# A change to a kernel

A Trainium2 kernel in raw Bass. Each change is traced through the code before it is run; then its result is given, and at the end why.

## The inputs

From the reference program:

~~~python
D_MODEL = 1024
BATCH = 1
SEQ = 512
DEPTH = 1
MIX_WIDTH = D_MODEL
ATTN_WIDTH = D_MODEL // 2
GDN_WIDTH = MIX_WIDTH - ATTN_WIDTH
DIFF_HEAD_DIM = 128
DIFF_QK_DIM = DIFF_HEAD_DIM // 2
DIFF_HEADS = ATTN_WIDTH // DIFF_HEAD_DIM
ATTN_BLOCK = 128
GDN_HEAD_DIM = 128
GDN_HEADS = GDN_WIDTH // GDN_HEAD_DIM
CONV_WIDTH = 4
GDN_CHUNK = 64
IN_COLS = 3 * ATTN_WIDTH + 4 * GDN_WIDTH + 2 * GDN_HEADS
N_KEYS = 128
N_EXPERTS = N_KEYS * N_KEYS
PEER_HEADS = 8
PEER_TOPK = 16
PEER_KEY_DIM = 256
PEER_HALF = PEER_KEY_DIM // 2
PEER_BLOCK = 128
MOD_CHUNKS = 6
NORM_EPS = 1e-6
NEG_INF = -1e30
kernel_name = "hymba_diffattn_gdn_peer_layer"
_drawn_inputs = setup_inputs
def setup_inputs(seed: int = 0) -> dict:
    key = jax.random.key(seed)
    ks = jax.random.split(key, 24)
    D = D_MODEL
    def nrm(k, shape, scale):
        return jax.random.normal(k, shape, jnp.float32) * scale
    dt = jnp.exp(jax.random.uniform(ks[10], (DEPTH, GDN_HEADS), jnp.float32,
                                    minval=math.log(1e-3), maxval=math.log(1e-1)))
    return {
        "x": nrm(ks[0], (BATCH, SEQ, D), 1.0),
        "c": nrm(ks[1], (BATCH, D), 1.0),
        "w_mod": nrm(ks[2], (DEPTH, D, MOD_CHUNKS * D), 0.5 * D ** -0.5),
        "b_mod": nrm(ks[3], (DEPTH, MOD_CHUNKS * D), 0.01),
        "pre_mix_gain": 1.0 + nrm(ks[4], (DEPTH, D), 0.02),
        "post_mix_gain": 1.0 + nrm(ks[5], (DEPTH, D), 0.02),
        "pre_ffn_gain": 1.0 + nrm(ks[6], (DEPTH, D), 0.02),
        "post_ffn_gain": 1.0 + nrm(ks[7], (DEPTH, D), 0.02),
        "w_in": nrm(ks[8], (DEPTH, D, IN_COLS), D ** -0.5),
        "conv_w": nrm(ks[9], (DEPTH, CONV_WIDTH, 3 * GDN_WIDTH), CONV_WIDTH ** -0.5),
        "a_log": jnp.log(jax.random.uniform(ks[11], (DEPTH, GDN_HEADS), jnp.float32,
                                             minval=1.0, maxval=16.0)),
        "dt_bias": dt + jnp.log(-jnp.expm1(-dt)),
        "lambda_q1": nrm(ks[12], (DEPTH, DIFF_QK_DIM), 0.1),
        "lambda_k1": nrm(ks[13], (DEPTH, DIFF_QK_DIM), 0.1),
        "lambda_q2": nrm(ks[14], (DEPTH, DIFF_QK_DIM), 0.1),
        "lambda_k2": nrm(ks[15], (DEPTH, DIFF_QK_DIM), 0.1),
        "attn_norm_gain": 1.0 + nrm(ks[16], (DEPTH, DIFF_HEAD_DIM), 0.02),
        "gdn_norm_gain": 1.0 + nrm(ks[17], (DEPTH, GDN_HEAD_DIM), 0.02),
        "w_out": nrm(ks[18], (DEPTH, MIX_WIDTH, D), MIX_WIDTH ** -0.5),
        "w_query": nrm(ks[19], (DEPTH, D, PEER_HEADS * PEER_KEY_DIM), D ** -0.5),
        "sub_keys": nrm(ks[20], (DEPTH, PEER_HEADS, 2, N_KEYS, PEER_HALF), PEER_HALF ** -0.5),
        "expert_down": nrm(ks[21], (DEPTH, N_EXPERTS, D), D ** -0.5),
        "expert_up": nrm(ks[22], (DEPTH, N_EXPERTS, D), D ** -0.5),
    }
def setup_inputs(seed=0):
    import zlib
    import numpy as np
    out = dict(_drawn_inputs(seed))
    spreads = {}
    factors = {'post_ffn_gain': 8.0, 'lambda_q2': 4.591, 'gdn_norm_gain': 3.018}
    for name, (base, spread) in spreads.items():
        noise = np.random.default_rng([zlib.crc32(name.encode()), seed]).standard_normal(out[name].shape)
        drawn = base * np.exp(spread * noise) if base else spread * noise
        out[name] = __import__('jax').numpy.asarray(drawn.astype(out[name].dtype))
    for name, factor in factors.items():
        out[name] = (out[name] * factor).astype(out[name].dtype)
    return out
~~~

## The kernel

This version passes the check below. Parts that the changes do not touch are left out, as marked.

~~~python
import math
from contextlib import ExitStack
import concourse.bass as bass
from concourse import mybir
F32 = mybir.dt.float32
F32R = mybir.dt.float32r
BF16 = mybir.dt.bfloat16
I32 = mybir.dt.int32
U32 = mybir.dt.uint32
ALU = mybir.AluOpType
ACT = mybir.ActivationFunctionType
AX_X = mybir.AxisListType.X
P = 128
D = 1024
SEQ = 512
KD = D // P
NB = SEQ // P
H = 4
HD = 128
QK = 64
# ... lines 21 to 23 left out
EPS = 1e-6
# ... lines 25 to 31 left out
T_KQ, T_GDN, T_Z, T_OUT, T_QUERY = 8, 12, 24, 28, 36
SLOT0 = T_KQ + 1
N_MOD = 48
T_DOWN = 52
T_UP = T_DOWN + N_TILES
T_ALL = T_UP + N_TILES
RAW = 4
SPLIT = 2
AHEAD = RAW + 2
WSLOT = 4
BEST = (3, 25, 57, 89)
NG = NB - 1
TD = NG * P
ROWS = 8
PICKS = PH * TOPK
APICK = 8
MGROUP = 16
DOWN_BANK = (6, 7, 4, 5)
GATE_TILE = 116
GATE_BANK = (4, 0)
CELLS = N_TILES * P * TD
# ... lines 53 to 59 stand in the diff
FILLS, FILL_FROM = 24, 13
GDN_ORDER = (4, 5, 6, 7, 0, 1, 2, 3, 8, 9, 10, 11)
WARM = 11
WARM_QUERY = 6
FINISH = (3, 0, 1, 2)
def mod_order(m):
    half, r = divmod(m, 24)
    return (3 * half + r % 2, r // 2) if r < 16 else (3 * half + 2, r - 16)
def build(nc, x, c, mod_tiles, mod_bias_col, gain_cols, in_tiles,
          ba_w, conv_col, a_log, dt_bias, lambdas, head_gain_cols, out_tiles, query_tiles, keys_t,
          expert_tiles, out):
    act_dram = nc.dram_tensor("act_scratch", (N_TILES, P, SEQ), F32).ap()
    gate_flat = nc.dram_tensor("gate_scratch", (CELLS + NG * P * PICKS,), F32).ap()
    gate_dram = gate_flat[0:CELLS].rearrange("(n p t) -> n p t", n=N_TILES, p=P)
    block_l = nc.dram_tensor("block_l_scratch", (P, 256), F32).ap()
    block_t = nc.dram_tensor("block_t_scratch", (P, 512), F32).ap()
    x1_dram = nc.dram_tensor("x1_scratch", (NB, P, D), F32).ap()
    with ExitStack() as ctx:
        def sem(name):
            return ctx.enter_context(nc.semaphore(name))
# ... lines 80 to 93 left out
        small = at("small", [P, 64], F32)
# ... lines 95 to 106 left out
        xn = at("xn", [P, NB, D], F32)
# ... lines 108 to 115 left out
        xs2 = at("xs2", [P, NB, D], F32, cursor[0] - 4 * D * 4)
# ... lines 117 to 119 left out
        osq = at("osq", [P, NB * D], F32, kq)
# ... lines 121 to 132 left out
        bias = at("bias", [P, 2, 512], F32, t_base)
# ... lines 134 to 176 left out
            return act_hi[:, k, :] if k < 4 else act_lo[:, k - 4, :]
        def o_lo(k):
            return act_hi[:, k + 4, :] if k < 4 else act_lo[:, k, :]
        M_NOT_AFTER, M_NOT_U, M_U, M_FIRST, MT = 0, 1, 2, 3, 4
        def mask4(m):
            return masks[:, m, :].unsqueeze(1).to_broadcast([P, H, P])
        def by_head(ap):
            return ap.rearrange("p (h n) -> p h n", h=H)
        def side(ap, k, odd):
            return ap.rearrange("p (q two b) -> p q two b", two=2, b=2 << k)[:, :, odd, :]
        def odd_T(t):
            return LM[:, t, H * CJ:2 * H * CJ]
        conv_w = mrow[:, 0:48].rearrange("p (n j) -> p n j", n=12)
        hgain = mrow[:, 48:50]
        lam_in = mrow[:, 304:560]
        lam = mrow[:, 560:564]
        eps_t = small[:, 0:1]
        ssq = small[:, 4:8]
        rstd = small[:, 8:12]
# ... lines 196 to 201 stand in the diff
        L_STORED = 8 * 16
        L_LOADED = L_STORED + 16
        T_STORED = L_LOADED + 2 * 16
        T_LOADED = T_STORED + 8 * 16
        TT_LOADED = 16 + 4 * 16
        ROW_BANK = (2, 3, 4, 5)
        QK_BANK = (6, 7, 4, 5)
        VK_BANK = (2, 0, 6, 6)
        def g16(i):
            return gsm[:, 16 * i:16 * i + 16]
        g_last = gsm[:, 144:160]
        sums = gsm[:, 216:264]
        qk_sums = gsm[:, 248:280]
        cum, cum_last, k_sums, q_sums = (gsm[:, 216 + 16 * i:232 + 16 * i] for i in range(4))
        o_ms = gsm[:, 176:208]
        def heads(g0):
            return o_ms.rearrange("p (b g) -> p b g", b=NB)[:, :, g0:g0 + 4]
        alog4 = gsm[:, 208:212]
        dt4 = gsm[:, 212:216]
        bank = [ctx.enter_context(nc.psum_tensor(f"bank{i}", [P, 512], F32)) for i in range(8)]
        cursor[0] = phase
        S = at("S", [P, NB, 2 * PH, P], F32)
# ... lines 224 to 246 left out
        idx_cell = at("idx_cell", [P, NG, P], U32)
        merged = at("merged", [P, NG, P], F32)
# ... lines 249 to 268 left out
        tokcol = small[:, 60:64]
# ... lines 270 to 272 left out
        s_used = sem("split_used")
# ... lines 274 to 287 left out
        s_ssq = sem("sum_of_squares")
        s_msq = sem("mean_square")
        s_rt = sem("root")
# ... lines 291 to 293 left out
        s_xs1 = sem("x1_scaled")
# ... lines 295 to 367 left out
        s_x1 = [sem(f"x1_ready{b}") for b in range(NB)]
# ... lines 369 to 373 left out
        s_act = sem("gelu_done")
        s_ast = [sem(f"act_stored{i}") for i in range(2)]
        s_best = sem("topk_best")
        s_gexp = sem("topk_exp")
        s_zm = sem("zeros_made")
        s_zst = sem("gate_cells_zeroed")
        s_mrg = sem("merged_gates_ready")
        s_sct = [sem(f"gate_groups_scattered{i}") for i in range(2)]
        s_ain, AIN0 = s_modl[0:4], 16 * 6
        s_gin, GIN0 = s_modl[4:8], 16 * 6
        s_cf = sem("coef_ready")
        s_chi = sem("coef_hi")
        s_clo = sem("coef_lo")
        s_x1l = sem("x1_landed")
        s_idx = sem("sparse_picks_ready")
        s_asp = [sem(f"picked_acts_landed{i}") for i in range(2)]
        s_csp = sem("picked_coefs_ready")
        s_rowl = [sem(f"picked_row_pair_landed{i}") for i in range(ROWS // 2)]
        s_axpy = sem("picked_row_added")
# ... lines 393 to 399 stand in the diff
        s_out = sem("out_stored")
        def mod_slot(m):
            if m < 16:
                t = modr[:, m % 8, :]
            elif 36 <= m < 40:
                home = zs[:] if m < 38 else qkvT[:, 8:12, :]
                t = home.rearrange("p (a b) n -> p a (b n)", a=2)[:, m % 2, :]
            elif m < 40:
                t = modx[:, m % 4, :] if m % 8 < 4 else modr[:, m % 4, :]
            else:
                t = modf[:, m % 8, :]
            return t, s_modl[m % 8], 16 * (m // 8 + 1)
        def raw_wait(eng, n):
            eng.wait_ge(s_raw[n % RAW], 16 * (n // RAW + 1))
        l_flat = LT[:].rearrange("p t (h n) -> p (t h) n", h=H)
        t_flat = Tm[:].rearrange("p t (h n) -> p (t h) n", h=H)
        l_cells = block_l.rearrange("(b g) (k m) -> b k g m", b=8, k=16)
        t_cells = block_t[:, 0:256].rearrange("(b g) (m n) -> b m g n", b=8, m=16)
        tt_flat = TT[:].rearrange("p t (h n) -> p (t h) n", h=H)
# ... lines 419 to 421 left out
        def _(sp):
            dq = sp.dma_start
            dq(c_row[0:1, :], c.unsqueeze(0)).then_inc(s_crow, 16)
            for b in range(NB):
                dq(xn[:, b, :], x[b]).then_inc(s_x[b], 16)
            for dst, src in [(gaincol[:], gain_cols), (modbcol[:], mod_bias_col), (baw[:], ba_w)]:
                dq(dst, src).then_inc(s_c, 16)
            def load_mod(m):
                if m == 16:
                    sp.wait_ge(s_xT, KD)
                if 8 <= m < 40:
                    sp.wait_ge(s_modu, m - 7)
                dst, landed, _ = mod_slot(m)
                dq(dst, mod_tiles[m]).then_inc(landed, 16)
            def load_raw(n, src, form=None):
                if n >= RAW:
                    sp.wait_ge(s_lo, n - RAW + 1)
# ... lines 439 to 458 left out
            for n in range(T_KQ, T_OUT):
# ... lines 460 to 467 left out
                if n == FILL_FROM:
                    sp.wait_ge(s_zm, 1)
# ... lines 470 to 472 left out
            sp.wait_ge(s_lt, NB)
            for b in range(4):
                r = slice(16 * b, 16 * b + 16)
                dq(l_cells[b], l_flat[r, :, r]).then_inc(s_blk, 16)
            sp.wait_ge(s_blk, L_STORED)
            dq(lblk[:], block_l.rearrange("p (k m) -> p k m", k=16)).then_inc(s_blk, 16)
            sp.wait_ge(s_lo, T_OUT)
            for n in range(4):
                load_raw(T_OUT + n, out_tiles[n])
            sp.wait_ge(s_lt, NB + 1)
            dq(block_t.rearrange("p (a k m) -> p a k m", a=2, k=16)[:, 0], tblk[:]).then_inc(s_blk, 16)
            dq(block_t.rearrange("p (a k m) -> p a k m", a=2, k=16)[:, 1], ttblk[:]).then_inc(s_blk, 16)
            sp.wait_ge(s_blk, T_STORED)
            sp.wait_ge(s_zt, 2)
            for b in range(4):
                r = slice(16 * b, 16 * b + 16)
                dq(t_flat[r, :, r], t_cells[b]).then_inc(s_blk, 16)
            for q in range(2):
                b = 2 * q + 1
                dq(tt_flat[16 * q:16 * q + 16, :, 16 * b:16 * b + 16], tt_cells[b]).then_inc(s_crow, 16)
            for n in range(4, 8):
                load_raw(T_OUT + n, out_tiles[n])
            sp.wait_ge(s_on, NB)
            for b in range(NB):
                dq(xn[:, b, :], x[b]).then_inc(s_xr, 16)
# ... lines 498 to 504 stand in the diff
            dq(keys[:], keys_t).then_inc(s_key, 16)
            for n in range(4, 16):
                load_raw(T_QUERY + n, query_tiles[n])
            for n in range(AHEAD):
                load_raw(T_DOWN + n, expert_tiles[n])
            def down_tiles(t0, count):
                with sp.Fori(0, count // 4) as i:
                    for j in range(4):
                        t = i * 4 + (t0 + j)
                        sp.wait_ge(s_act, t + 1)
                        dq(act_dram[t], aout[:, j % 2, :]).then_inc(s_ast[j % 2], 16)
                        sp.wait_ge(s_lo, t + (T_DOWN + AHEAD - RAW + 1))
                        slot = (T_DOWN + AHEAD + j) % RAW
                        dq(raw[:, slot, :], expert_tiles[t + AHEAD]).then_inc(s_raw[slot], 16)
            def gates_in(t, j):
                dq(a_in[:, j, :], act_dram[t, :, 0:TD]).then_inc(s_ain[j], 16)
                dq(g_in[:, j, :], gate_dram[t]).then_inc(s_gin[j], 16)
            down_tiles(0, 8)
            for m in range(40, N_MOD):
                load_mod(m)
            down_tiles(8, N_TILES - 12)
            sp.wait_ge(s_idx, 1)
            for r in range(2):
                sp.wait_ge(s_sct[r], 8 * PICKS * NG)
            for r in range(2):
                sp.wait_ge(s_ast[r], 16 * 4)
# ... lines 531 to 533 left out
            for r in range(2):
                sp.wait_ge(s_ast[r], 16 * (N_TILES // 2))
            def up_tile(t, j, raw_more, gates_more):
                slot = (T_UP + AHEAD + j) % RAW
                if raw_more:
                    sp.wait_ge(s_lo, t + (T_UP + AHEAD - RAW + 1))
                    dq(raw[:, slot, :], expert_tiles[t + (N_TILES + AHEAD)]).then_inc(s_raw[slot], 16)
                if gates_more:
                    sp.wait_ge(s_cf, t + RAW)
                    gates_in(t + 2 * RAW - 1, (j + RAW - 1) % RAW)
            for r in range(RAW - 1):
                sp.wait_ge(s_cf, r + 1)
                gates_in(r + RAW, r)
            with sp.Fori(0, N_TILES // 4 - 2) as i:
# ... lines 548 to 553 left out
            for b in FINISH:
                for half in range(2):
                    if b == FINISH[-1] or half == 0:
                        sp.wait_ge(s_yo[b], half + 1)
                    if b == FINISH[-1]:
                        w = slice(half * 512, (half + 1) * 512)
# ... lines 560 to 562 left out
            sp.wait_ge(s_out, 16 * (NB + 1))
        @block.gpsimd
        def _(pool):
# ... lines 566 to 568 left out
            g.memset(small[:, 0:1], EPS)
# ... lines 570 to 634 left out
            for n in range(T_OUT + 2, T_QUERY):
# ... lines 636 to 639 left out
            for n in range(2):
                pool.wait_ge(s_hi, T_QUERY + n + 1)
                g.tensor_tensor(wlo4[:, 2 + n, :], raw[:, (T_QUERY + n) % RAW, :],
                                whi4[:, 2 + n, :].bitcast(F32), ALU.subtract).then_inc(s_lo, 1)
            for n in range(T_QUERY + 2, T_QUERY + 4):
                lo(n, n)
            lows(T_QUERY + 4, T_DOWN)
# ... lines 647 to 654 left out
            for b in range(NG):
                for k in range(PICKS):
# ... lines 657 to 661 left out
                    paced = [FIRST_PACED + m * (LAST_PACED - FIRST_PACED) // (NG * PICKS)
# ... lines 663 to 694 left out
        def _(act):
            sc = nc.scalar
            def hi(n):
                if T_Z <= n < T_OUT:
# ... lines 699 to 701 left out
                    act.wait_ge(s_used, n - SPLIT + 1)
# ... lines 703 to 706 left out
                if n >= T_DOWN or T_QUERY <= n < T_QUERY + 2:
                    sc.copy(whi4[:, n % WSLOT if n >= T_DOWN else 2 + n - T_QUERY, :],
                            raw[:, n % RAW, :]).then_inc(s_hi, 1)
                    return
                if T_QUERY + 2 <= n < T_QUERY + 4:
                    act.wait_ge(s_used, T_QUERY)
                elif n >= SPLIT:
                    act.wait_ge(s_used, n - SPLIT + 1)
                sc.copy(whi[:, n % SPLIT, :], raw[:, n % RAW, :]).then_inc(s_hi, 1)
            act.wait_ge(s_pool, 1)
            sc.activation(rx[:, 0:1], eps_t, ACT.Silu)
            for b in range(2):
                act.wait_ge(s_x[b], 16)
                sc.activation(qkvT[:, 2 * b:2 * b + 2, :], xn[:, b, :].rearrange("p (a n) -> p a n", a=2),
                              ACT.Square, accum_out=ssq[:, b:b + 1]).then_inc(s_ssq, 1)
# ... lines 722 to 725 left out
            sc.activation(rx[:, 1:2], eps_t, ACT.Sqrt)
            act.wait_ge(s_ssq, 2)
            act.wait_ge(s_xsd, 2)
            sc.activation(rstd, ssq, ACT.Sqrt, scale=1.0 / D, bias=eps_t).then_inc(s_rt, 1)
            act.wait_ge(s_rr, 1)
            for b in range(NB):
                sc.mul(diag[:, b, :], ident[:], rstd[:, b:b + 1]).then_inc(s_dg, 1)
# ... lines 733 to 735 left out
            def h_made(k):
# ... lines 737 to 743 left out
                sc.activation(wk[:, k % 4, :], bank[0][:] if k == 0 else qkvT[:, k, :], ACT.Identity,
                              bias=bcol[:, 0, k:k + 1], scale=acol[:, 0, k:k + 1]).then_inc(s_hf, 1)
# ... lines 746 to 768 left out
            def shifted(half, buf):
                for k in range(KD + 1):
                    if k < KD and k % 2 == 0:
# ... lines 772 to 775 left out
                        sc.activation(buf[:, k % 4, :], bank[k][:], ACT.Identity,
                                      bias=bcol[:, half, k:k + 1],
                                      scale=acol[:, half, k:k + 1]).then_inc(s_hf, 1)
# ... lines 779 to 785 left out
            act.wait_ge(s_used, T_KQ - 1)
# ... lines 787 to 789 left out
            act.wait_ge(s_used, T_KQ)
            def kq_scaled(c, ps):
                dst, scale = (qaT, QK ** -0.5) if c % 2 else (kaT, 1.0)
                sc.mul(dst[:, c // 2, :], ps[:], scale).then_inc(s_kq, 1)
            for c in range(H):
                kq_scaled(c, bank[4 + c])
            def kq_copy(n):
                act.wait_ge(s_used, n + 1)
                kq_scaled(H + n - T_KQ, bank[n % 2])
            def last_tap(n):
                act.wait_ge(s_used, n + 1)
                c = GDN_ORDER[n - T_GDN]
                sc.mul(qkvT[:, c, :], bank[n % 2][:], conv_w[:, c, 3:4]).then_inc(s_vtap, 1)
            def z_copy(n):
                act.wait_ge(s_used, n + 1)
# ... lines 805 to 810 left out
            sc.activation(g16(G_BETA), g16(G_BETA), ACT.Exp, scale=-1.0)
            sc.activation(g16(G_SP), g16(G_AY), ACT.Exp, scale=-1.0)
            sc.activation(alog4, alog4, ACT.Exp)
            sc.drain()
            sc.activation(g16(G_LNB), g16(G_BETA), ACT.Ln, bias=1.0)
            sc.activation(g16(G_SP), g16(G_SP), ACT.Ln, bias=1.0).then_inc(s_lame, 1)
            def exps(i):
                act.wait_ge(s_mx, i + 1)
                n = (i % NB + 1) * P
                for m in range(2):
                    last = sc.activation(pr[:, i % 2, m, 0:n], pr[:, i % 2, m, 0:n], ACT.Exp,
                                         bias=asm[:, i % 2, m:m + 1], scale=-1.0,
                                         accum_out=asm[:, i % 2, 4 + m:5 + m])
# ... lines 824 to 830 left out
            def attn_squares(h, junk):
                act.wait_ge(s_oa, NB * h + NB)
                for b in range(NB):
                    last = sc.activation(junk[:, h, b * P:(b + 1) * P], onat[:, b, h * HD:(h + 1) * HD], ACT.Square,
                                         accum_out=o_ms[:, 8 * b + h:8 * b + h + 1])
                if h == H - 1:
                    last.then_inc(s_asq, 1)
            for s in range(H * NB):
                n = SLOT0 + s
                if s == H * NB - 1:
                    act.wait_ge(s_oa, QSUM_AT + 1)
                    sc.activation(qk_sums, qk_sums, ACT.Ln, bias=eps_t).then_inc(s_l2r, 1)
# ... lines 843 to 866 left out
                if s in (8, 11):
# ... lines 868 to 870 left out
                    for c in range(c0, c0 + 4):
                        sc.activation(l2r[:, c, :], qkvT[:, c, :], ACT.Square).then_inc(s_sq, 1)
# ... lines 873 to 880 left out
            for b in range(4, 8):
                r = slice(16 * b, 16 * b + 16)
# ... lines 883 to 895 left out
            def head_squares(b, g0, junk):
                for g in range(g0, g0 + H):
                    last = sc.activation(junk[:, b, (g % H) * HD:(g % H + 1) * HD],
                                         onat[:, b, g * HD:(g + 1) * HD], ACT.Square,
                                         accum_out=o_ms[:, 8 * b + g:8 * b + g + 1])
# ... lines 901 to 910 left out
            def copy_turned(m):
                act.wait_ge(s_tr, m + 1)
                r = slice(0, CJ if m < NB else P)
# ... lines 914 to 927 left out
            for b in range(4, 8):
                r = slice(16 * b, 16 * b + 16)
# ... lines 930 to 938 left out
            sc.activation(heads(0), heads(0), ACT.Sqrt, scale=1.0 / HD, bias=eps_t).then_inc(s_asq, 1)
# ... lines 940 to 957 left out
            def o_rounded(k):
# ... lines 959 to 963 left out
                sc.activation(o_hi(k), bank[6 + k % 2][:], ACT.Identity,
                              scale=hgain[:, k // 4:k // 4 + 1]).then_inc(s_ohi, 1)
# ... lines 966 to 968 left out
            for c in range(NCH):
# ... lines 970 to 975 left out
                for n in (c - 1, c) if c == NCH - 1 else (c - 1,):
                    if n >= 0:
                        act.wait_ge(s_oms, n + 1)
                        rows = o_ms[:, 8 * n + 4:8 * n + 8]
                        sc.activation(rows, rows, ACT.Sqrt).then_inc(s_omr, 1)
            def out_hi(n):
                raw_wait(act, n)
                if n >= T_OUT + 4:
                    act.wait_ge(s_used, n - 3)
                sc.copy(out_weights(n)[0][:], raw[:, n % RAW, :].rearrange("p (a n) -> p a n", a=2)
                        ).then_inc(s_hi, 1)
            out_hi(T_OUT + 2)
            out_hi(T_OUT + 3)
            for k in range(4, KD, 2):
                o_rounded(k)
                o_rounded(k + 1)
                out_hi(T_OUT + 2 + k // 2)
            def y_square(b, half):
                return sc.activation(osq[:, (2 * b + half) * 512:(2 * b + half + 1) * 512],
                                     bank[4 * half + b][:], ACT.Square,
                                     accum_out=ssq2[:, 2 * b + half:2 * b + half + 1])
            out_hi(T_OUT + 6)
# ... lines 998 to 1009 stand in the diff
                if b < NB - 1:
                    act.wait_ge(s_yb, b + 1)
# ... lines 1012 to 1027 stand in the diff
            def scores_copied(n):
                act.wait_ge(s_qs, n + 1)
                sc.copy(S[:, :, n, :], bank[4 + n % 2][:].rearrange("p (b n) -> p b n", b=NB)
                        ).then_inc(s_S, 1)
            for n in range(16):
                act.wait_ge(s_used, T_QUERY + n + 1)
                if n >= 2:
                    act.wait_ge(s_qs, n - 1)
                sc.copy(qTs[:, n % 2, :], bank[n % 4][:]).then_inc(s_qT, 1)
                if n == 0:
                    act.wait_ge(s_x1o, 16 * NB)
                else:
                    scores_copied(n - 1)
                if n >= 2:
                    hi(T_QUERY + n + 2)
            scores_copied(15)
            def hi_of_down(i, j, t0):
                n = T_DOWN + 3 + t0 + j
                act.wait_ge(s_raw[n % RAW], i * 16 + 16 * (n // RAW + 1))
                sc.copy(whi4[:, n % WSLOT, :], raw[:, n % RAW, :]).then_inc(s_hi, 1)
            def gelu_of(i, j, t0, guarded=True):
                act.wait_ge(s_used, i * 4 + (T_DOWN + t0 + j + 1))
# ... lines 1050 to 1083 left out
            def up_ahead(t, i, j, more):
                if more:
                    act.wait_ge(s_used, t + T_UP)
                    round_coef(t + 3, j + 3)
                    n = T_UP + 3 + j
                    act.wait_ge(s_raw[n % RAW], i * 16 + 16 * (n // RAW + 1))
                    sc.copy(whi4[:, n % WSLOT, :], raw[:, n % RAW, :]).then_inc(s_hi, 1)
            with act.Fori(0, N_TILES // 4 - 1) as i:
                for j in range(4):
                    up_ahead(i * 4 + j, i, j, True)
            up_ahead(N_TILES - 4, N_TILES // 4 - 1, 0, True)
            def out_square(b, half):
                w = slice(half * 512, (half + 1) * 512)
                return sc.activation(ysq[:, b, w], ysp[:, w] if b == NG else bank[2 * b + half][:],
                                     ACT.Square, accum_out=ssq2[:, 2 * b + half:2 * b + half + 1])
            for n, b in enumerate(FINISH):
                for half in range(2):
                    if b < NG:
                        act.wait_ge(s_yb, NB - 1 + 2 * b + half + 1)
                    elif half == 0:
                        act.wait_ge(s_axpy, PICKS)
# ... lines 1105 to 1113 stand in the diff
            def split_wait(n):
                pe.wait_ge(s_lo, n + 1)
            def column_tile(slot, out_bank, h_low=None, whi=whi, wlo=wlo, between=None, at=(2, 4)):
                for k in range(KD):
                    if between is not None and k in at:
                        between(k - at[0])
                    if h_low is not None:
                        pe.wait_ge(s_hlo, h_low + k + 1)
                    w = slice(k * P, (k + 1) * P)
                    mm(out_bank[:], whi[:, slot, w], act_hi[:, k, :], start=(k == 0), stop=False)
                    mm(out_bank[:], whi[:, slot, w], act_lo[:, k, :], start=False, stop=False)
                    last = mm(out_bank[:], wlo[:, slot, w], act_hi[:, k, :], start=False,
                              stop=(k == KD - 1))
                last.then_inc(s_used, 1)
            def first_kq_part(slot, q):
                for c in range(H):
                    for kk in range(2):
                        k = 2 * q + kk
                        w = slice((2 * c + kk) * P, (2 * c + kk + 1) * P)
# ... lines 1133 to 1136 left out
                last.then_inc(s_used, 1)
# ... lines 1138 to 1146 left out
            for k in range(KD):
                for b in range(NB):
                    if k == 0:
                        pe.wait_ge(s_dg, b + 1)
                    last = mm(bank[k][:, b * P:(b + 1) * P], xn[:, b, k * P:(k + 1) * P], diag[:, b, :],
                              start=True, stop=True)
                last.then_inc(s_xT, 1)
            def natural_by_block(q):
                for kk in range(2):
                    k = 2 * q + kk
                    pe.wait_ge(s_hlo, k + 1)
                    w = slice(kk * 512, (kk + 1) * 512)
                    for b in range(NB):
                        a = slice(b * P, (b + 1) * P)
# ... lines 1161 to 1164 left out
                last.then_inc(s_used, 1)
# ... lines 1166 to 1190 left out
            def scores(i):
# ... lines 1192 to 1200 left out
                for m in range(2):
                    r = slice(m * QK, (m + 1) * QK)
# ... lines 1203 to 1240 left out
            def blk(t):
                return slice(t * P, (t + 1) * P)
            def hs(h):
                return slice(h * HD, (h + 1) * HD)
            def cj(h):
                return slice(h * CJ, (h + 1) * CJ)
# ... lines 1247 to 1469 left out
            def out_tile(n):
# ... lines 1471 to 1481 left out
                last.then_inc(s_used, 1)
# ... lines 1483 to 1488 left out
            for b in range(NB):
                for q in range(4):
# ... lines 1491 to 1493 left out
                        split_wait(n)
                    for kk in range(2):
                        k = 2 * q + kk
                        o = bank[4 + b][:]
                        mm(o, o_hi(k)[:, blk(b)], h[:, kk, :], start=(k == 0), stop=False)
                        mm(o, o_hi(k)[:, blk(b)], l[:, kk, :], start=False, stop=False)
                        last = mm(o, o_lo(k)[:, blk(b)], h[:, kk, :], start=False, stop=(k == KD - 1))
                    if b == NB - 1:
                        last.then_inc(s_used, 1)
                if b < NB - 1:
                    last.then_inc(s_yb, 1)
            for b in range(NB - 1):
                pe.wait_ge(s_xs, b + 1)
                for k in range(KD - 1):
                    if b == 0 and k >= 5:
                        pe.wait_ge(s_x1[k - 4], 1)
                    nc.tensor.transpose(bank[k][:, blk(b)], xs2[:, b, blk(k)], ident[:])
                if b >= 1:
                    for _ in range(WARM_QUERY):
# ... lines 1513 to 1518 stand in the diff
            def key_scores(n):
                pe.wait_ge(s_qT, n + 1)
                if n == 0:
                    pe.wait_ge(s_key, 16)
                if n >= 2:
                    pe.wait_ge(s_S, n - 1)
                for b in range(NB):
                    last = mm(bank[4 + n % 2][:, blk(b)], qTs[:, n % 2, blk(b)], keys[:, n, :],
                              start=True, stop=True)
                last.then_inc(s_qs, 1)
            def query_part(n, k):
                h, l = whi4[:, 2 + n, blk(k)], wlo4[:, 2 + n, blk(k)]
                mm(bank[n][:], h, act_hi[:, k, :], start=(k == 0), stop=False)
                mm(bank[n][:], h, act_lo[:, k, :], start=False, stop=False)
                last = mm(bank[n][:], l, act_hi[:, k, :], start=False, stop=(k == KD - 1))
                if k == KD - 1:
                    last.then_inc(s_used, 1)
            split_wait(T_QUERY + 1)
            for k in range(KD):
# ... lines 1538 to 1542 left out
            for n in range(2, 17):
                if n < 16:
                    split_wait(T_QUERY + n)
# ... lines 1546 to 1569 left out
            def up_half(j, b, half, start, stop):
                a = blk(b)
                w = slice(half * 512, (half + 1) * 512)
# ... lines 1573 to 1579 left out
            def up_tile(t, j, start):
                pe.wait_ge(s_lo, t + (T_UP + 1))
                pe.wait_ge(s_clo, t + 1)
                for b in range(NG):
# ... lines 1584 to 1587 left out
                last.then_inc(s_used, 1)
# ... lines 1589 to 1593 left out
            for t in range(N_TILES - 4, N_TILES - LAST):
                up_tile(t, t % 4, False)
            for b in range(NG):
                for half in range(2):
                    for t in range(N_TILES - LAST, N_TILES):
# ... lines 1599 to 1602 left out
                    last.then_inc(s_yb, 1)
        @block.vector
        def _(dve):
            v = nc.vector
            tt, ts, stt = v.tensor_tensor, v.tensor_scalar, v.scalar_tensor_tensor
# ... lines 1608 to 1617 left out
            for k in range(6):
                ts(xk[:, k * P:(k + 1) * P], xo, k, None, ALU.logical_shift_right)
            v.drain()
            ts(masks[:, M_FIRST, :], xk[:, 0:P], 1, None, ALU.is_equal)
            ts(masks[:, MT:MT + 6, :], xk[:, 0:6 * P].rearrange("p (k n) -> p k n", k=6), 1, None,
# ... lines 1623 to 1627 left out
            ts(masks[:, M_NOT_AFTER, :], lt, -1.0, -NEG, ALU.add, ALU.mult)
            ts(masks[:, M_NOT_U, :], masks[:, M_U, :], -1.0, -NEG, ALU.add, ALU.mult)
            ts(negm[:], rel[:], 0.0, NEG, ALU.is_lt, ALU.mult).then_inc(s_xij, 1)
            def mod_tile(m):
# ... lines 1632 to 1636 left out
                v.tensor_tensor_reduce(out=t, in0=t, in1=gate_f[:], scale=1.0, scalar=0.0, op0=ALU.mult,
                                       op1=ALU.add, accum_out=modcol[:, part, k:k + 1]).then_inc(s_modu, 1)
            def mod_columns(half, k0, k1):
                v.drain()
                w = slice(k0, k1)
# ... lines 1642 to 1644 left out
                stt(out=acol[:, half, w], in0=acol[:, half, w], scalar=1.0, in1=gaincol[:, half, w],
# ... lines 1646 to 1659 left out
            for b in range(2, NB):
                dve.wait_ge(s_x[b], 16)
                v.tensor_tensor_reduce(out=qkvT[:, 2 * b:2 * b + 2, :].rearrange("p a n -> p (a n)"),
                                       in0=xn[:, b, :], in1=xn[:, b, :], scale=1.0, scalar=0.0, op0=ALU.mult,
                                       op1=ALU.add, accum_out=ssq[:, b:b + 1]).then_inc(s_xsd, 1)
            dve.wait_ge(s_c, 16 * 3)
            dve.wait_ge(s_rt, 1)
            v.reciprocal(rstd, rstd).then_inc(s_rr, 1)
# ... lines 1668 to 1694 left out
            def conv_part(n, ps, j):
# ... lines 1696 to 1699 left out
                return stt(out=o[:, s:], in0=ps[:, 0:SEQ - s], scalar=conv_w[:, c, j:j + 1],
# ... lines 1701 to 1712 left out
            ts(hgain[:, 0:1], hgain[:, 0:1], 1.0 - LAMBDA_INIT, None, ALU.mult)
# ... lines 1714 to 1723 left out
            ts(lam[:, 2:3], lam[:, 2:3], LAMBDA_INIT, -1.0, ALU.add, ALU.mult)
# ... lines 1725 to 1731 left out
            stt(out=g16(G_AY), in0=g16(G_Y), scalar=-1.0, in1=g16(G_Y), op0=ALU.mult,
# ... lines 1733 to 1736 left out
            ts(g16(G_BETA), g16(G_BETA), 1.0, None, ALU.add)
            ts(g16(G_LNB), g16(G_LNB), -1.0, LOG_FLOOR, ALU.mult, ALU.max)
            stt(out=g16(G_SP), in0=g16(G_Y), scalar=0.0, in1=g16(G_SP), op0=ALU.max, op1=ALU.add)
            v.drain()
            v.reciprocal(g16(G_BETA), g16(G_BETA))
            stt(out=th(g16(G_LOG)), in0=th(g16(G_SP)), scalar=-1.0,
                in1=alog4.unsqueeze(1).to_broadcast([P, NB, H]), op0=ALU.mult, op1=ALU.mult)
            def biased(i):
                h, b = divmod(i, NB)
                n = (b + 1) * P
                if b == 0:
                    stt(out=bias[:, h % 2, :], in0=rel[:], scalar=-(2.0 ** (-8.0 * (h + 1) / H)),
# ... lines 1749 to 1753 left out
                for m in range(2):
                    last = v.tensor_tensor_reduce(
                        out=pr[:, i % 2, m, 0:n], in0=bank[2 + 2 * (i % 2) + m][:, 0:n],
                        in1=bias[:, h % 2, 512 - n:512], scale=-1.0, scalar=3e38,
                        op0=ALU.add, op1=ALU.min, accum_out=asm[:, i % 2, m:m + 1])
                last.then_inc(s_mx, 1)
            def difference(i):
# ... lines 1761 to 1766 left out
                ts(pr[:, i % 2, 0, 0:n], pr[:, i % 2, 0, 0:n], a[:, 0:1], None, ALU.mult)
                v.drain()
                stt(out=pr[:, i % 2, 0, 0:n], in0=pr[:, i % 2, 1, 0:n], scalar=a[:, 1:2],
# ... lines 1770 to 1779 left out
            def log_columns():
                dve.wait_ge(s_l2r, 1)
                stt(out=g16(G_A), in0=k_sums, scalar=0.5, in1=cum, op0=ALU.mult, op1=ALU.add)
                tt(g16(G_B), cum, g16(G_LNB), ALU.add)
                stt(out=g16(G_C), in0=q_sums, scalar=-0.5, in1=cum, op0=ALU.mult, op1=ALU.add)
                v.drain()
                stt(out=g16(G_B), in0=k_sums, scalar=-0.5, in1=g16(G_B), op0=ALU.mult, op1=ALU.add)
                ts(g16(G_C), g16(G_C), math.log(HD ** -0.5), None, ALU.add)
                tt(g16(G_DEC), cum_last, g16(G_A), ALU.subtract).then_inc(s_gcol2, 1)
            def decay_args(out, t, row_bank, mask):
                for h in range(H):
                    w = slice(h * HD, (h + 1) * HD)
                    last = stt(out=out[:, t, w], in0=bank[row_bank][:, w],
# ... lines 1793 to 1861 left out
            dve.wait_ge(s_used, T_OUT)
# ... lines 1863 to 1876 left out
            def joined(t):
                dve.wait_ge(s_tt, 2 * NB + t + 1)
                ts(by_head(TT[0:CJ, t, :])[:, :, CJ:HD],
# ... lines 1880 to 1901 left out
            def mean_squares(t):
                dve.wait_ge(s_osq, t + 1)
                rows = o_ms[:, 8 * t + 4:8 * t + 8]
                ts(rows, rows, 1.0 / HD, EPS, ALU.mult, ALU.add).then_inc(s_oms, 1)
# ... lines 1906 to 1913 left out
            def gated_heads(k):
                dve.wait_ge(s_oT, k + 1)
                stt(out=zs[:, k - 4, :], in0=bank[6 + k % 2][:], scalar=hgain[:, 1:2], in1=zs[:, k - 4, :],
                    op0=ALU.mult, op1=ALU.mult).then_inc(s_gz, 1)
            def o_remainder(k):
# ... lines 1919 to 1922 left out
                stt(out=o_lo(k), in0=bank[6 + k % 2][:], scalar=hgain[:, k // 4:k // 4 + 1],
# ... lines 1924 to 1926 left out
                dve.wait_ge(s_wS, c + 1)
                tt(vnew[:], u[:, c, :], bank[0][:], ALU.subtract).then_inc(s_vn, 1)
                if c == 0:
                    o_remainder(0)
                if c >= 1:
                    mean_squares(c - 1)
                if c < NCH - 1:
                    dve.wait_ge(s_car, c + 1)
                    dve.wait_ge(s_kv, c + 1)
                    tt(state[:], carried, bank[1][:], ALU.add).then_inc(s_st, 1)
                if c < NCH - 1:
                    o_remainder(c + 1)
                if c >= 2:
                    normed_heads(c - 2)
            normed_heads(NB - 2)
            mean_squares(NB - 1)
            normed_heads(NB - 1)
            for k in range(4, KD, 2):
                gated_heads(k)
# ... lines 1946 to 1956 stand in the diff
                v.drain()
# ... lines 1958 to 1966 stand in the diff
            for b in range(NB):
                dve.wait_ge(s_yqa, b + 1)
# ... lines 1969 to 1987 stand in the diff
                    v.drain()
                ts(hfl2[:, (k + 1) % 4, :], bank[k + 1][:], acol[:, 1, k + 1:k + 2], bcol[:, 1, k + 1:k + 2],
                   ALU.mult, ALU.add).then_inc(s_hfo, 1)
                low(1, k, hfl2)
                low(1, k + 1, hfl2)
            split = [T_DOWN + POOL_DOWN]
            def splits(count):
                for _ in range(count):
                    n = split[0]
                    if n == T_DOWN + POOL_DOWN:
                        dve.wait_ge(s_lo, n)
                    dve.wait_ge(s_hi, n + 1)
                    tt(wlo4[:, n % WSLOT, :], raw[:, n % RAW, :], whi4[:, n % WSLOT, :].bitcast(F32),
                       ALU.subtract).then_inc(s_lo, 1)
                    split[0] += 1
            def top16(lists, between):
                half = len(lists) // 2
                def maxima(part, w):
                    for vals, _, src in part:
# ... lines 2007 to 2014 left out
                first, second = slice(0, 8), slice(8, 16)
# ... lines 2016 to 2035 left out
            def sparse_picks():
                ts(idx_row[:], esp[:], float(N_TILES * P), None, ALU.add)
                ts(idx_act[:], esp[:], float(SEQ), tokcol[:, NG:NB], ALU.mult, ALU.add)
                v.tensor_copy(gsp[:], pick[:, 2, :]).then_inc(s_idx, 1)
            def merge(b):
# ... lines 2041 to 2044 left out
                ts(cell[:], esp[:], float(TD), tokcol[:, b:b + 1], ALU.mult, ALU.add)
                ts(spare[:], iotaN[:], float(P), tokcol[:, b:b + 1], ALU.mult, ALU.add)
                v.drain()
                v.tensor_copy(first_f[:], first_u[:])
                stt(out=spare[:], in0=spare[:], scalar=float(CELLS + b * P * (PICKS - 1)), in1=cell[:],
# ... lines 2050 to 2057 left out
                for k in range(PICKS):
                    if k % 16 == 0:
                        v.drain()
                    last = stt(out=junk[:, k % 16, :], in0=esp[:], scalar=esp[:, k:k + 1], in1=pick[:, 2, :],
                               op0=ALU.is_equal, op1=ALU.mult, accum_out=merged[:, b, k:k + 1])
# ... lines 2063 to 2096 left out
            def retrieve(b):
# ... lines 2098 to 2110 left out
                for m, (op, arg) in enumerate([(ALU.logical_shift_right, 4), (ALU.bitwise_and, 15)]):
                    ts(posi[:], pos[:], arg, None, op)
# ... lines 2113 to 2125 left out
                stt(out=esp[:], in0=pick[:, 0, :], scalar=float(P), in1=pick[:, 1, :],
# ... lines 2127 to 2136 left out
                if b < NG:
# ... lines 2138 to 2159 left out
            def add_row(k):
                q = k // APICK
                if k % APICK == 0:
                    w = slice(k, k + APICK)
# ... lines 2164 to 2168 left out
                if k == 0:
                    ts(ysp[:], rows[:, 0, :], c, None, ALU.mult).then_inc(s_axpy, 1)
                else:
                    stt(out=ysp[:], in0=rows[:, k % ROWS, :], scalar=c, in1=ysp[:], op0=ALU.mult,
# ... lines 2173 to 2178 left out
                clo_of(t)
            v.drain()
            coef_of(4)
            added = 0
            for t in range(N_TILES - 3):
                clo_of(t + 3)
                while added < min(PICKS, (t - 4) * 11 // 10):
                    add_row(added)
                    added += 1
                splits(1)
                if t + 5 < N_TILES:
                    coef_of(t + 5)
            while added < PICKS:
                add_row(added)
                added += 1
            def finish(n):
                b = FINISH[n]
                def by_gate(half):
                    w = slice(half * 512, (half + 1) * 512)
                    tt(yo[:, b, w], ysp[:, w] if b == NG else bank[2 * b + half][:], gate_f[:, w], ALU.mult)
# ... lines 2199 to 2207 stand in the diff
                v.drain()
                for half in range(2):
                    w = slice(half * 512, (half + 1) * 512)
                    last = stt(out=yo[:, b, w], in0=yo[:, b, w], scalar=rstd[:, b:b + 1], in1=x1[:, b, w],
                               op0=ALU.mult, op1=ALU.add)
                    if half == 1 or n == NB - 1:
                        last.then_inc(s_yo[b], 1)
            dve.wait_ge(s_x1l, 16 * NB)
            for n in range(NB):
                finish(n)
def kernel(**inputs):
    import numpy as np
    import concourse.bacc as bacc
    from concourse import mybir as mb
    from concourse.bass_utils import run_bass_kernel_spmd
    a = {k: np.asarray(v) for k, v in inputs.items()}
    w_mod = a["w_mod"][0].reshape(D, 6, KD, P).transpose(1, 2, 3, 0)
    b_mod = a["b_mod"][0].reshape(6, KD, P)
    def column_tiles(w):
# ... lines 2227 to 2269 left out
~~~

## The check

Each version is built for the chip and then run in the instruction-level simulator with its race detector on. The run must end, and the outputs must be finite and agree with the reference within bounds. A version can fail by a data race, a semaphore race, a deadlock, NaN or inf, wrong values, a read of memory that it has not written, or a refusal by the build. The simulator fills memory that was never written with NaN and refuses most reads of bytes that still belong to an earlier tile.

## Change 1, to the kernel above

~~~diff
--- before.py
+++ after.py
@@ -53,7 +53,7 @@
 SGROUP = 8
 FIRST_PACED, LAST_PACED = 7, 124
 POOL_DOWN = 9
-LAST = 2
+LAST = 3
 EARLY = 30
 MOD_BETWEEN = {1: 33, 2: 35}
 MOD_LAST = {0: 32, 1: 34, 2: 36, 4: 37, 6: 38, 8: 39}
@@ -196,6 +196,7 @@
         ssq2 = small[:, 32:40]
         asm = small[:, 40:52].rearrange("p (s v) -> p s v", s=2)
         rx = small[:, 56:60]
+        ssqh = small[:, 24:28]
         G_BETA, G_Y, G_AY, G_SP, G_LNB, G_A, G_DEC, G_BEXP, G_LOG = range(9)
         G_C, G_B = G_Y, G_AY
         KSUM_AT, QSUM_AT = 9, 12
@@ -393,7 +394,6 @@
         s_yb = sem("y_block_done")
         s_yq = sem("y_squares")
         s_yqa = sem("y_first_half_squares")
-        s_ym = sem("y_mean_square")
         s_ysq = sem("y_half_squared")
         s_yr = sem("y_root")
         s_yo = [sem(f"out_ready{b}") for b in range(NB)]
@@ -498,7 +498,7 @@
             for n in range(4):
                 load_raw(T_QUERY + n, query_tiles[n])
             for b in range(NB):
-                sp.wait_ge(s_x1[b], 1)
+                sp.wait_ge(s_x1[b], 2)
                 dq(x1_dram[b], xn[:, b, :]).then_inc(s_x1o, 16)
             sp.wait_ge(s_hlo, 2 * KD)
             sp.wait_ge(s_x1o, 16 * NB)
@@ -998,12 +998,11 @@
             out_hi(T_OUT + 7)
             for b in range(NB):
                 y_square(b, 0).then_inc(s_yqa, 1)
+            act.wait_ge(s_yqa, NB)
+            sc.activation(ssq2[:, 0:2 * NB:2], ssq2[:, 0:2 * NB:2], ACT.Identity, scale=1.0 / D, bias=eps_t)
             def x1_scale(b):
                 act.wait_ge(s_rx, b + 1)
                 sc.mul(xs2[:, b, :], xn[:, b, :], rx[:, b:b + 1]).then_inc(s_xs, 1)
-            def x1_sqrt(b):
-                act.wait_ge(s_msq, b + 1)
-                sc.activation(rx[:, b:b + 1], rx[:, b:b + 1], ACT.Sqrt).then_inc(s_rt, 1)
             hi(T_QUERY)
             hi(T_QUERY + 1)
             for b in range(NB):
@@ -1012,16 +1011,22 @@
                 else:
                     act.wait_ge(s_used, T_QUERY)
                 y_square(b, 1).then_inc(s_yq, 1)
-                if b >= 1:
-                    x1_sqrt(b - 1)
-                act.wait_ge(s_ym, b + 1)
-                sc.activation(rstd[:, b:b + 1], rstd[:, b:b + 1], ACT.Sqrt).then_inc(s_yr, 1)
+                act.wait_ge(s_yq, b + 1)
+                sc.activation(rstd[:, b:b + 1], ssq2[:, 2 * b + 1:2 * b + 2], ACT.Sqrt, scale=1.0 / D,
+                              bias=ssq2[:, 2 * b:2 * b + 1]).then_inc(s_yr, 1)
                 if b >= 1:
                     x1_scale(b - 1)
                 act.wait_ge(s_x1[b], 1)
-                sc.activation(osq[:, b * D:(b + 1) * D], xn[:, b, :], ACT.Square,
+                sc.activation(osq[:, b * D:b * D + 512], xn[:, b, 0:512], ACT.Square,
                               accum_out=ssq[:, b:b + 1]).then_inc(s_ssq, 1)
-            x1_sqrt(NB - 1)
+                act.wait_ge(s_ssq, 2 * b + 3)
+                sc.activation(ssq[:, b:b + 1], ssq[:, b:b + 1], ACT.Identity, scale=1.0 / D, bias=eps_t)
+                act.wait_ge(s_x1[b], 2)
+                sc.activation(osq[:, b * D + 512:(b + 1) * D], xn[:, b, 512:D], ACT.Square,
+                              accum_out=ssqh[:, b:b + 1]).then_inc(s_ssq, 1)
+                act.wait_ge(s_ssq, 2 * b + 4)
+                sc.activation(rx[:, b:b + 1], ssqh[:, b:b + 1], ACT.Sqrt, scale=1.0 / D,
+                              bias=ssq[:, b:b + 1]).then_inc(s_rt, 1)
             shifted(1, hfl2)
             hi(T_QUERY + 2)
             hi(T_QUERY + 3)
@@ -1105,9 +1110,13 @@
                     last = out_square(b, half)
                     if half == 0:
                         last.then_inc(s_ysq, 1)
+                        act.wait_ge(s_ysq, n + 1)
+                        sc.activation(ssq2[:, 2 * b:2 * b + 1], ssq2[:, 2 * b:2 * b + 1], ACT.Identity,
+                                      scale=1.0 / D, bias=eps_t)
                 last.then_inc(s_yq, 1)
-                act.wait_ge(s_ym, NB + n + 1)
-                sc.activation(rstd[:, b:b + 1], rstd[:, b:b + 1], ACT.Sqrt).then_inc(s_yr, 1)
+                act.wait_ge(s_yq, NB + n + 1)
+                sc.activation(rstd[:, b:b + 1], ssq2[:, 2 * b + 1:2 * b + 2], ACT.Sqrt, scale=1.0 / D,
+                              bias=ssq2[:, 2 * b:2 * b + 1]).then_inc(s_yr, 1)
         @block.tensor
         def _(pe):
             mm = nc.tensor.matmul
@@ -1513,6 +1522,8 @@
                         mm(bank[6][:, blk(NB - 1)], ident[:], ident[:], start=True, stop=True)
             pe.wait_ge(s_xs1, 1)
             for k in range(KD):
+                if k == KD // 2:
+                    pe.wait_ge(s_xs1, 2)
                 for b in range(NB) if k == KD - 1 else (NB - 1,):
                     last = nc.tensor.transpose(bank[k][:, blk(b)], xs2[:, b, blk(k)], ident[:])
                 last.then_inc(s_xT, 1)
@@ -1946,11 +1957,6 @@
                 gated_heads(k + 1)
                 o_remainder(k)
                 o_remainder(k + 1)
-            def block_mean(b):
-                dve.wait_ge(s_yq, b + 1)
-                tt(rstd[:, b:b + 1], ssq2[:, 2 * b:2 * b + 1], ssq2[:, 2 * b + 1:2 * b + 2], ALU.add)
-                v.drain()
-                ts(rstd[:, b:b + 1], rstd[:, b:b + 1], 1.0 / D, EPS, ALU.mult, ALU.add).then_inc(s_ym, 1)
             def block_root(b):
                 dve.wait_ge(s_yr, b + 1)
                 v.reciprocal(rstd[:, b:b + 1], rstd[:, b:b + 1])
@@ -1958,9 +1964,6 @@
             def y_by_gate(b, half):
                 w = slice(half * 512, (half + 1) * 512)
                 tt(xs2[:, b, w], bank[4 * half + b][:], gate_m[:, w], ALU.mult)
-            def x1_mean(b):
-                dve.wait_ge(s_ssq, 3 + b)
-                ts(rx[:, b:b + 1], ssq[:, b:b + 1], 1.0 / D, EPS, ALU.mult, ALU.add).then_inc(s_msq, 1)
             def x1_root(b):
                 dve.wait_ge(s_rt, 2 + b)
                 v.reciprocal(rx[:, b:b + 1], rx[:, b:b + 1]).then_inc(s_rx, 1)
@@ -1969,19 +1972,18 @@
                 y_by_gate(b, 0)
             dve.wait_ge(s_xr, 16 * NB)
             for b in range(NB):
-                if b >= 1:
-                    x1_mean(b - 1)
-                block_mean(b)
+                dve.wait_ge(s_yq, b + 1)
                 y_by_gate(b, 1)
-                if b >= 1:
-                    x1_root(b - 1)
                 block_root(b)
-                stt(out=xn[:, b, :], in0=xs2[:, b, :], scalar=rstd[:, b:b + 1], in1=xn[:, b, :],
-                    op0=ALU.mult, op1=ALU.add).then_inc(s_x1[b], 1)
-            x1_mean(NB - 1)
-            x1_root(NB - 1)
+                for half in range(2):
+                    w = slice(half * 512, (half + 1) * 512)
+                    stt(out=xn[:, b, w], in0=xs2[:, b, w], scalar=rstd[:, b:b + 1], in1=xn[:, b, w],
+                        op0=ALU.mult, op1=ALU.add).then_inc(s_x1[b], 1)
+                x1_root(b)
             v.drain()
-            ts(xs2[:, NB - 1, :], xn[:, NB - 1, :], rx[:, NB - 1:NB], None, ALU.mult).then_inc(s_xs1, 1)
+            for half in range(2):
+                w = slice(half * 512, (half + 1) * 512)
+                ts(xs2[:, NB - 1, w], xn[:, NB - 1, w], rx[:, NB - 1:NB], None, ALU.mult).then_inc(s_xs1, 1)
             for k in range(0, KD, 2):
                 dve.wait_ge(s_xT, KD + k + 2)
                 if k >= 4:
@@ -2199,9 +2201,6 @@
                 dve.wait_ge(s_ysq, n + 1)
                 by_gate(0)
                 dve.wait_ge(s_yq, NB + n + 1)
-                tt(rstd[:, b:b + 1], ssq2[:, 2 * b:2 * b + 1], ssq2[:, 2 * b + 1:2 * b + 2], ALU.add)
-                v.drain()
-                ts(rstd[:, b:b + 1], rstd[:, b:b + 1], 1.0 / D, EPS, ALU.mult, ALU.add).then_inc(s_ym, 1)
                 by_gate(1)
                 dve.wait_ge(s_yr, NB + n + 1)
                 v.reciprocal(rstd[:, b:b + 1], rstd[:, b:b + 1])
~~~

### Trace

1. Hunks in order.
   - `LAST` goes from 2 to 3.
   - `ssqh = small[:, 24:28]` is new.
   - `s_ym` is gone.
   - SP waits `s_x1[b]` for 2 before storing `xn`.
   - ACT mid phase: a strided Identity on `ssq2`, the `rstd` root taken from `ssq2`, and two half squares of `xn` with an Identity on `ssq` and a Sqrt into `rx`.
   - ACT tail: Identity on `ssq2[2b]`, then the root with that column as bias.
   - PE: a second `s_xs1` wait at k = 4.
   - DVE: `block_mean` and `x1_mean` removed; x1 and the block-3 scaling split into halves; the means removed from `finish`.

2. `LAST = 3`. `range(N_TILES - 4, N_TILES - LAST)` becomes 124 only, and the interleaved group is 125, 126, 127. The weight slots are 1, 2, 3 of `WSLOT = 4`, all distinct.
   - Could a consumer wait for an `s_used` count that no longer comes? `up_tile` increments it per tile, so 124 still brings it to T_UP+125. The last printed ACT wait is `up_ahead(N_TILES - 4, ...)`, with `act.wait_ge(s_used, t + T_UP)` = T_UP+124.
   - That call overwrites slot 127 % 4 = 3, held by tile 123, whose `s_used` is still counted. DVE `splits` follows `s_hi`.
   - `s_yb` still gets 3 + 6 increments, and the tail waits `NB - 1 + 2 * b + half + 1`, at most 9. The body at 1599-1602 is left out.

3. `ssqh` covers columns 24 to 27. The printed names use 0, 4:8, 8:12, 32:40, 40:52, 56:60 and 60:64, so no overlap shows. Its first write is the Square's `accum_out`; its first read is the Sqrt after `act.wait_ge(s_ssq, 2 * b + 4)`. No unwritten column is read. `accum_out` overwrites rather than adds, since `ssq` and `ssq2` were already reused without clearing.

4. Strided Identity: `ssq2[:, 0:2*NB:2]` is columns 0, 2, 4, 6, the four first-half sums.
   - `act.wait_ge(s_yqa, NB)` covers all four producers. The result is sum/D + EPS.
   - It carries no increment. Does the Sqrt's `bias=ssq2[:, 2 * b:2 * b + 1]` read it stale? Between them stands `y_square(b, 1).then_inc(s_yq, 1)` and `act.wait_ge(s_yq, b + 1)`. The Trainium skill's PSUM page gives ScalarE's queue as strict FIFO and says an increment attached to an engine instruction fires at its completion. A later ACT instruction's completion therefore covers the Identity.
   - That wait also covers the `accum_out` column 2b+1 used as input.
   - Operands: SBUF in, SBUF out, [P, 1] bias, dim 0 untouched by the step. Legal.

5. `s_ssq` counts. Two early increments come from `for b in range(2)`. Then each b adds two.
   - b = 0: first half reaches 3, wait 2*0+3 = 3; second reaches 4, wait 4.
   - b = 1: 5 and 6. b = 3: 9 and 10. All match.
   - Identity on `ssq[:, b]` is again followed by the second Square and its wait before Sqrt uses it as bias.
   - `s_rt` starts at 1 from the early root and rises to 2+b, which is what `x1_root` waits for.

6. x1 in halves. DVE for b: wait `s_yq` b+1, `y_by_gate(b, 1)`, `block_root` (wait `s_yr` b+1, reciprocal, then the printed `v.drain()`), two `stt` each incrementing `s_x1[b]`, then `x1_root`.
   - Does removing `block_mean` expose bank 4+b to ACT and DVE together? The explicit `dve.wait_ge(s_yq, b + 1)` replaces its wait, so ACT's square is finished first.
   - The drain orders `xs2` second half and `rstd` before the `stt`s.
   - ACT reads `xn[:, b, 0:512]` after `s_x1[b]` ≥ 1 while DVE writes 512:1024; the bytes are disjoint. The second Square waits for 2. SP also waits for 2.

7. PE's `pe.wait_ge(s_x1[k - 4], 1)` was left at 1. It guards banks 5 and 6 for blocks 1 and 2. Is 1 now too early? The first `stt` of block b follows `y_by_gate(b, 1)`, the DVE read of bank 4+b, and follows `s_yr`, after ACT's square. Both readers are done, so 1 suffices. Bank 4 is covered through `s_xs` ≥ 1: the scaling waits `s_rx` ≥ 1, from `x1_root(0)`.

8. Deadlock trip.
   - b = 0: ACT squares, roots, then waits `s_x1[0]`; DVE gives 1 and 2, then waits `s_rt` 2; ACT gives it.
   - b = 1: ACT squares and gives `s_yr` 2 before `x1_scale(0)`, which needs `s_rx` 1, incremented by DVE at the end of trip 0. DVE waits `s_yq` 2, which ACT issues without needing anything later of DVE.
   - b = 3: ACT waits `s_used` T_QUERY, from the y matmuls ahead of PE's transposes. Then `x1_scale(2)` needs `s_rx` 3, from trip 2. `x1_root(3)` needs `s_rt` 5, which ACT gives after `s_x1[3]` = 2.
   - No cycle appears. `xs2[:, b]` is rewritten by ACT only after `s_rx` b+1, which follows both `stt` reads on DVE.

9. Block 3 halves. After `v.drain()`, two `ts` increment `s_xs1` to 1 and 2.
   - PE transposes `blk(0)` to `blk(3)`, columns 0 to 511, after 1; at k = 4 it waits for 2. At k = 7 all b are transposed, after 2. The columns match the halves.
   - New overlap: ACT's `shifted` may begin while DVE still scales the second half. Could `hfl2` share bytes with `xs2`? In the earlier version PE was still reading `xs2` for k = 1 to 7, all blocks at k = 7, while `shifted` ran after the first `s_xT`, so sharing would already have been a conflict. For `xn`, SP's unrelated store reads it in the same window. The layout and part of `shifted` are left out, so nothing further can be settled there.

10. Tail. `s_ysq` gets one per n and ACT waits n+1 before the Identity in place on `ssq2[2b]`.
    - Second half: increment `s_yq` to NB+n+1, wait the same, Sqrt, `s_yr` to NB+n+1. First trip: 5 and 5; last: 8 and 8.
    - DVE keeps `s_ysq`, `s_yq` and `s_yr`, so `by_gate(0)` and `by_gate(1)` still follow ACT's bank reads.
    - With `s_ym` gone, ACT no longer depends on DVE inside the trip. `rstd[:, b]` is written by ACT and then inverted by DVE after `s_yr`, with `v.drain()` before use. Its old readers, the mid-phase `stt`s, precede through x1 and everything after.

11. Values: sqrt(second/D + (first/D + EPS)) equals the earlier root of the mean plus EPS, with only rounding differences. The same holds for `rx`.

12. Weighing. No printed line gives a fault. The riskiest new access is the `ssq2` bias read after an Identity without an increment, closed by `act.wait_ge(s_yq, b + 1)` on a later instruction of the same FIFO engine. What remains is the left-out body of the interleaved tail for three tiles and the left-out layout. The forecast is that the version passes.

Verdict before the run: it passes the check (chance of passing: 83 in 100).

### Result

The version passed the check. It also gave the right result on a Trainium2 chip.

## Why change 1 passed

A near version failed with a data race:

~~~text
PsumBankConflict: PSUM bank conflict (core 0): Activation READ(bank4) and the earlier DVE READ(bank4) both use PSUM bank 4, partitions 0-31, and nothing orders them: the earlier instruction is DVE instruction #489 and engine Activation is only synchronized with DVE instructions through #484.
Prior Instruction I-8022 : DVE TensorTensor wait:S[y_block_done]>=1 out=[dt.float32@xs2_72_set+512:[[4096, 128], [1, 512]]] in=[dt.float32@bank4_set:[[512, 128], [1, 512]], dt.float32@gate_m_57_set+512:[[1024, 128], [1, 512]]] op=AluOpType.mult 
[cut]
~~~

From that version to this one:

~~~diff
--- before.py
+++ after.py
@@ -1973,8 +1973,5 @@
             dve.wait_ge(s_xr, 16 * NB)
             for b in range(NB):
-                if b < NB - 1:
-                    dve.wait_ge(s_yb, b + 1)
-                else:
-                    dve.wait_ge(s_used, T_QUERY)
+                dve.wait_ge(s_yq, b + 1)
                 y_by_gate(b, 1)
                 block_root(b)
@@ -2204,6 +2201,5 @@
                 dve.wait_ge(s_ysq, n + 1)
                 by_gate(0)
-                if b < NG:
-                    dve.wait_ge(s_yb, NB - 1 + 2 * b + 2)
+                dve.wait_ge(s_yq, NB + n + 1)
                 by_gate(1)
                 dve.wait_ge(s_yr, NB + n + 1)
~~~

The easiest place to break was the second-half read of bank 4 + b. ACT's `y_square(b, 1)` and DVE's `y_by_gate(b, 1)` both read `bank[4 * half + b]`, and for blocks 0 to 2 ACT starts on `s_yb`. In the kernel before the change, `block_mean(b)` stood ahead of the multiply and its `dve.wait_ge(s_yq, b + 1)` kept DVE behind ACT's square. The change deletes `block_mean` but puts that same wait directly before `y_by_gate(b, 1)`.

The near version waited there for `s_yb` instead: `dve.wait_ge(s_yb, b + 1)`. Both readers then woke on the same PE increment. The message shows this for b = 0: a DVE TensorTensor with `wait:S[y_block_done]>=1`, input `bank4` and output at `xs2` + 512, against an Activation READ of bank 4. The ACT instruction is not printed; it is likely `y_square(0, 1)`. The `s_yr` wait in `block_root(b)` comes after the multiply, too late to help.

The deciding rule is in the message and in the Trainium skill's PSUM page: two engines on one bank and quadrant need an order, reads against reads included. This version also ran correctly on a chip; the near one on a chip is not run.

The trace in hindsight. The forecast was right. Step 6 decided it: it asked whether removing `block_mean` exposes bank 4 + b to ACT and DVE together, and closed that with the explicit `s_yq` wait. Step 12 ranked the `ssq2` bias read as riskiest instead; the near run shows the bank read as a real break point.

One sentence of step 10 is too broad: it says ACT no longer depends on DVE inside the trip, but in the first tail trip (`FINISH[0]` is 3) ACT still waits `s_axpy`, which DVE raises in `add_row` before `finish`, so the verdict is not touched. The recounted values hold: `s_ssq` 3, 4, 5, 6 up to 9, 10; `s_yb` at most 9; tail `s_yq` 5 to 8; weight slots 1, 2, 3.

Step 2 leaned on the left-out interleaved body, and step 9 on the left-out layout and part of `shifted`. The pass settles those doubts for this build. Step 4's inference from FIFO order was accepted by the checker.

To carry over. When a removed helper held the only wait that put one engine's read of a PSUM bank after another's, check that the remaining read still waits for the other reader's completion and not merely for the matmul that filled the bank.
